# A change to a kernel

A Trainium2 kernel in Tile. Each change is traced through the code before it is run; then its result is given, and at the end why.

## The inputs

From the reference program:

~~~python
D_MODEL = 1024
BATCH = 1
SEQ = 256
DEPTH = 1
HEAD_DIM = 64
ROT_DIM = HEAD_DIM // 4
ROPE_THETA = 500000.0
QBLK = 128
DA_HEADS = 4
DA_V_DIM = 2 * HEAD_DIM
DA_QK_W = DA_HEADS * 2 * HEAD_DIM
DA_V_W = DA_HEADS * DA_V_DIM
DIL_PAIRS = ((128, 1), (512, 4), (2048, 16))
DIL_GROUPS = len(DIL_PAIRS)
DIL_HEADS = 8
DIL_W = DIL_HEADS * HEAD_DIM
IN_COLS = 2 * DA_QK_W + DA_V_W + 3 * DIL_GROUPS * DIL_W + 2 * D_MODEL
N_EXPERTS = 32
TOP_K = 4
D_FF = D_MODEL
SWIGLU_ALPHA = 1.702
SWIGLU_LIMIT = 7.0
MOE_BLK = 128
DN_ALPHA = (2 * DEPTH) ** 0.25
DN_BETA = (8 * DEPTH) ** -0.25
EPS = 1e-5
kernel_name = "hybrid_diffattn_dilated_moe_deepnorm"
_drawn_inputs = setup_inputs
def setup_inputs(seed: int = 0) -> dict:
    key = jax.random.key(seed)
    ks = jax.random.split(key, 24)
    f32 = jnp.float32
    L = DEPTH
    def nrm(k, shape, scale):
        return jax.random.normal(k, shape, f32) * scale
    return {
        "x": nrm(ks[0], (BATCH, SEQ, D_MODEL), 1.0),
        "w_in": nrm(ks[1], (L, D_MODEL, IN_COLS), D_MODEL ** -0.5),
        "b_gate": nrm(ks[2], (L, 2 * D_MODEL), 0.02),
        "lam_q1": nrm(ks[3], (L, HEAD_DIM), 0.1),
        "lam_k1": nrm(ks[4], (L, HEAD_DIM), 0.1),
        "lam_q2": nrm(ks[5], (L, HEAD_DIM), 0.1),
        "lam_k2": nrm(ks[6], (L, HEAD_DIM), 0.1),
        "subln_g": 1.0 + nrm(ks[7], (L, DA_V_DIM), 0.02),
        "w_oa": nrm(ks[8], (L, DA_V_W, D_MODEL), DA_V_W ** -0.5),
        "w_ob": nrm(ks[9], (L, DIL_W, D_MODEL), DIL_W ** -0.5),
        "w_o": nrm(ks[10], (L, D_MODEL, D_MODEL), DN_BETA * D_MODEL ** -0.5),
        "ln1_g": 1.0 + nrm(ks[11], (L, D_MODEL), 0.02),
        "ln1_b": nrm(ks[12], (L, D_MODEL), 0.02),
        "w_router": nrm(ks[13], (L, D_MODEL, N_EXPERTS), D_MODEL ** -0.5),
        "b_router": nrm(ks[14], (L, N_EXPERTS), 0.01),
        "w_gu": nrm(ks[15], (L, N_EXPERTS, D_MODEL, 2 * D_FF), D_MODEL ** -0.5),
        "b_gu": nrm(ks[16], (L, N_EXPERTS, 2 * D_FF), 0.02),
        "w_down": nrm(ks[17], (L, N_EXPERTS, D_FF, D_MODEL), DN_BETA * D_FF ** -0.5),
        "b_down": nrm(ks[18], (L, N_EXPERTS, D_MODEL), 0.02),
        "ln2_g": 1.0 + nrm(ks[19], (L, D_MODEL), 0.02),
        "ln2_b": nrm(ks[20], (L, D_MODEL), 0.02),
    }
def setup_inputs(seed=0):
    import zlib
    import numpy as np
    out = dict(_drawn_inputs(seed))
    spreads = {}
    factors = {'b_gate': 7.744,
     'lam_q1': 4.492,
     'lam_k1': 3.65,
     'lam_q2': 8.0,
     'subln_g': 5.358,
     'b_router': 4.492,
     'b_gu': 8.0,
     'b_down': 6.44,
     'ln2_g': 2.835,
     'ln2_b': 2.949}
    for name, (base, spread) in spreads.items():
        noise = np.random.default_rng([zlib.crc32(name.encode()), seed]).standard_normal(out[name].shape)
        drawn = base * np.exp(spread * noise) if base else spread * noise
        out[name] = __import__('jax').numpy.asarray(drawn.astype(out[name].dtype))
    for name, factor in factors.items():
        out[name] = (out[name] * factor).astype(out[name].dtype)
    return out
~~~

## The kernel

This version passes the check below. Parts that the changes do not touch are left out, as marked.

~~~python
from contextlib import ExitStack
import concourse.bass as bass
import concourse.tile as tile
from concourse import mybir
from concourse._compat import with_exitstack
F32 = mybir.dt.float32
F32R = mybir.dt.float32r
BF = mybir.dt.bfloat16
I32 = mybir.dt.int32
U32 = mybir.dt.uint32
AF = mybir.ActivationFunctionType
OP = mybir.AluOpType
AX = mybir.AxisListType
PSUM = bass.MemoryType.PSUM
T = 256
D = 1024
NE = 32
ALPHA = 2.0 ** 0.25
EPS = 1e-5
LAMBDA_INIT = 0.2
NEG = -1e30
BLOCKS = {2: (64, 64), 3: (64, 64)}
BLOCKS.update({_r: (64,) for _r in (0, 1, *range(4, 18))})
BLOCKS.update({_r: (32,) for _r in range(18, NE)})
_by = {"d": [2, 3], "l": list(range(4, 18)), "s": list(range(18, NE))}
SCHED = [(r, BLOCKS[r]) for r in [0, 1] + [_by[x].pop(0) for x in "sssdsssdssllsllsllslllslllslls"]]
NST = 2
SEQUENCE = [(j, c) for j in (0, 1) for c in (0, 1)] + [(0, 4), (0, 5), (1, 2), (1, 3), (1, 4), (1, 5)]
SEQUENCE[2:2] = [(0, 2), (0, 3)]
for _j in range(2, NE):
    _out = [(_j - 1, 4), (_j - 1, 5)] if _j > 2 else []
    _end = [(_j, 2), (_j, 3)]
    SEQUENCE += [(_j, 0), (_j, 1)] + (_out + _end if _j < NE - 1 else _end + _out)
SEQUENCE += [(NE - 1, 4), (NE - 1, 5)]
RESIDUAL = 10
SLOT = 4112
AHEAD, PITCH = 3, 12
PARTS = (3, 6, 7, 8, 10, 12)
FILLS = [(5, 6, 1), (11, 7, 1), (12, 3, 1), (13, 2, 1), (17, 6, 1), (18, 1, 1), (18, 6, 1)]
DIL = """77 s00; 79 n00 s01; 81 n01; 82 s10; 83 t0; 84 n10 u0 s11; 86 n11 s20; 88 t1 n20 s21; 89 u1; 90 n21 s30;
    92 n30 s31; 94 n31; 98 o0; 99 t2; 100 u2 o1; 101 t3; 102 u3 o2; 103 o3"""
VCS = (("a", 0), ("a", 2), ("a", 4), ("a", 6)), (("a", 0), ("a", 0), ("v", 0), ("v", 0))
POOLS = (82, 85, 88, 91, 94, 95, 97, 99)
C_ID, C_IO = 0, 128
C_KEY, C_POS, C_CAP, C_IOE, C_FOLD = 256, 288, 320, 352, 384
C_KEYC, C_ECOL, C_NH = 416, 417, 418
C_IO32, C_SUM = 419, 547
NCONST = 611
C_TRI, C_CC, C_SS = 0, 128, 160
NFIRST = 192
@with_exitstack
def layer(ctx: ExitStack, tc: tile.TileContext, x_tok, x_t, wmix, b_gate, lam, subln, ln, lnc, w_r, b_r, *rest):
    nc = tc.nc
    EW = rest[0:4] + rest[8:10]
    more, mask0, w_mixed, (b_down, consts, first, masks, out) = rest[4], rest[5], rest[6:8] + rest[10:12], rest[12:]
    def bcast(ap):
        return bass.AP(tensor=ap.tensor, offset=ap.offset, ap=[[0, 128]] + [list(a) for a in ap.ap])
    cp = ctx.enter_context(tc.tile_pool(name="cp", bufs=1, side="left"))
    ringa = ctx.enter_context(tc.tile_pool(name="ringa", bufs=3, side="left"))
    xp = ctx.enter_context(tc.tile_pool(name="xp", bufs=1, side="right"))
    gp = ctx.enter_context(tc.tile_pool(name="gp", bufs=1, side="right"))
    xw = [ringa.tile([128, 4, 768], F32, tag="slot", name="xw") for _ in range(2)]
    for k0, k1 in ((0, 1), (1, 2), (2, 4), (4, 6), (6, 8)):
        nc.sync.dma_start(xw[k0 // 4][:, k0 % 4:k0 % 4 + k1 - k0], x_t[:, k0:k1])
    x1 = xp.tile([128, 2, D], F32)
    def wchunk(i):
        w = ringa.tile([128, SLOT], F32, tag="slot", name="w")
        nc.sync.dma_start(w[:, 0:4096], wmix[i - 1] if i < 16 else w_mixed[i - 16])
        return w
    wch = {1: wchunk(1)}
    cst = cp.tile([128, NCONST], F32)
    nc.sync.dma_start(cst[:, 0:C_IO32], consts)
    nc.sync.dma_start(cst[:, C_IO32:], more)
    ident = cst[:, C_ID:C_ID + 128]
    mhalf = cst[:, C_NH:C_NH + 1]
    lrow = cp.tile([32, 128], F32)
    nc.sync.dma_start(lrow, ln)
    tri = cp.tile([128, 128], BF)
    ones = cp.tile([128, 128], BF)
    man = ctx.enter_context(tc.manual_schedule())
    nc.vector.memset(ones, 1.0)
    mix = ExitStack()
    att = ExitStack()
    mp = mix.enter_context(tc.tile_pool(name="mp", bufs=1, side="right"))
    ws = mix.enter_context(tc.tile_pool(name="ws", bufs=4, side="right"))
    att2 = ExitStack()
    early = ctx.enter_context(tc.tile_pool(name="ringe", bufs=1, side="left"))
    ytile = gp.tile([128, SLOT], F32R, tag="g0", name="ytile")
    g4 = gp.tile([128, SLOT], F32, tag="g1", name="vgates")[:, 0:4096].rearrange("p (i f) -> p i f", i=2)
    ap = att.enter_context(tc.tile_pool(name="ap", bufs=1, side="left"))
    sc = att2.enter_context(tc.tile_pool(name="sc", bufs=2, side="right"))
    ps1s = ExitStack()
    ps1 = ps1s.enter_context(tc.tile_pool(name="ps1", bufs=1, space=PSUM))
    cs1 = ap.tile([128, NFIRST], F32)
    nc.sync.dma_start(cs1, first)
    msk = ap.tile([128, 896], F32)
    nc.sync.dma_start(msk[:, 0:256], mask0)
    nc.sync.dma_start(msk[:, 256:], masks)
    lamt = ap.tile([128, 4, 64], F32, name="lamt")
    slg = ap.tile([128, 128], F32, name="slg")
    nc.sync.dma_start(lamt.rearrange("p a d -> p (a d)"), bcast(lam))
    nc.sync.dma_start(slg, bcast(subln))
    def small(shape, name):
        return ws.tile(shape, F32, name=name, bufs=1)
    wr = small([128, 8, NE], "wr")
    brow = small([128, NE], "brow")
    csr = small([128, NE], "csr")
    wrg = small([128, 8, NE], "wrg")
    lg = small([128, 2, NE], "lg")
    lts = small([128, 128], "lts")
    eq = small([128, 2, 4, NE], "eq")
    bc = mp.tile([128, D], F32, tag="bc", name="bgate")
    def slots8(names, n):
        return [mp.tile([128, 2064], F32R, tag=f"a{i}", name=x)[:, 0:2048].rearrange("p (k t) -> p k t", k=n)
                for i, x in enumerate(names)]
    xh, xl = slots8(("xh", "xl"), 8)
    def split(h, l, src, engine=nc.vector):
        nc.scalar.copy(h, src)
        engine.tensor_tensor(l, src, h.bitcast(F32), op=OP.subtract)
    warm = ps1.tile([128, 128], F32, tag="s", name="warm", bufs=2)
    for i in range(31):
        nc.tensor.matmul(warm, ones, ones, start=i == 0, stop=i == 30)
    lsum = cp.tile([128, 4], F32)
    waiting = []
    def step(f):
        f()
        for d in waiting:
            d[0] -= 1
        due = [d for d in waiting if d[0] <= 0]
        waiting[:] = [d for d in waiting if d[0] > 0]
        for d in due:
            d[1]()
    def later(delay, f):
        waiting.append([delay, f])
    def drain():
        while waiting:
            waiting.pop(0)[1]()
    CH = [0, 1, 2, 3, 4, 6, 7, 9, 10, 5, 8, 11, 12, 16, 13, 14, 15, 17, 18, 19]
    SEQ = []
    for i in CH:
        SEQ += [(i, k, 0) for k in range(8)] if i < 16 else [(i, k, c) for c in range(2) for k in range(4)]
    parts, made = {}, [0]
    def fresh():
        h = ws.tile([128, 512], F32R, tag="wh", name="wh")
        l = ws.tile([128, 512], F32R, tag="wl", name="wl")
        return h, l
    def ahead(n):
        while made[0] < min(n, len(SEQ)):
            i, k, c = SEQ[made[0]]
            made[0] += 1
            if i == 0:
                split(xh[:, k], xl[:, k], xw[k // 4][:, k % 4, 0:T])
            if (i, c) == (19, 0):
                if k == 0:
                    w3.append(gp.tile([128, SLOT], F32R, tag="g1", name="w3"))
                hl = [w3[0][:, (2 * k + u) * 512:(2 * k + u) * 512 + 512] for u in range(2)]
            else:
                hl = fresh()
            if i == 0:
                src = xw[k // 4][:, k % 4, T:]
            elif i < 16:
                src = wch[i][:, k * 512:k * 512 + 512]
            else:
                src = wch[i][:, c * 2048 + k * 512:c * 2048 + k * 512 + 512]
            split(*hl, src, nc.gpsimd if made[0] - 1 in POOLS else nc.vector)
            parts[i, k, c] = hl
    w3 = []
    def tile_of(x, t):
        return x[..., t * 128:t * 128 + 128]
    def turn_of(x, t):
        return x[:, t:T:2]
    def classes(x):
        return x.rearrange("p (t c i) -> p c i t", t=2, c=4)
    def three(o, ah, al, hl, k, t, first, last, of=tile_of):
        h, l = of(ah[:, k], t), of(al[:, k], t)
        n = 0
        for o in o if isinstance(o, tuple) else (o,):
            cs = slice(n, n + o.shape[1])
            n = cs.stop
            nc.tensor.matmul(o, h, hl[0][:, cs], start=first, stop=False)
            nc.tensor.matmul(o, h, hl[1][:, cs], start=False, stop=False)
            nc.tensor.matmul(o, l, hl[0][:, cs], start=False, stop=last)
    def run(i, k, c, acc, ah, al, ka, first, last, of=tile_of):
        p = CH.index(i)
        s_ = SEQ.index((i, k, c)) % 8
        if s_ == (1 if p else 5) and p + 2 < len(CH):
            wch[CH[p + 2]] = wchunk(CH[p + 2])
        ahead(8 * p + s_ + 1 + AHEAD)
        def f():
            for t in range(2):
                three(acc[t], ah, al, parts[i, k, c], ka, t, first, last, of)
        step(f)
        for hook in hooks.get((p, s_), ()):
            hook()
    hooks = {}
    def at(p, s_, f):
        hooks.setdefault((p, s_), []).append(f)
    def proj(i, of=turn_of):
        acc = [ps1.tile([128, 512], F32, tag="acc", name="acc", bufs=4) for _ in range(2)]
        for k in range(8):
            run(i, k, 0, acc, xh, xl, k, k == 0, k == 7, of)
        return acc
    def proj_qk(i):
        acc = proj(i)
        stage[0] += 1
        q = qs[:, stage[0] % 2]
        for t in range(2):
            nc.scalar.copy(q[:, t], acc[t])
        qv = q.rearrange("p t (h e) -> p t h e", e=64)
        qT = ap.tile([128, 4, T], F32, tag="qkT", name="qT", bufs=6)
        def flip(t):
            p = ps1.tile([128, 4, 128], F32, tag="tp", name="tp", bufs=2)
            for c in range(4):
                nc.tensor.transpose(p[:, c], q[:, t, c * 128:c * 128 + 128], ident)
            nc.vector.tensor_copy(qT[:, :, t * 128:t * 128 + 128], p)
        for t in range(2):
            ra = ap.tile([128, 8, 16], F32, tag="ra", name="ra", bufs=2)
            rb = ap.tile([128, 8, 16], F32, tag="rb", name="rb", bufs=2)
            cc = cs1[:, C_CC + 16 * t:C_CC + 16 * t + 16][:, None, :].to_broadcast([128, 8, 16])
            s0 = cs1[:, C_SS + 16 * t:C_SS + 16 * t + 8][:, None, :].to_broadcast([128, 8, 8])
            s1 = cs1[:, C_SS + 16 * t + 8:C_SS + 16 * t + 16][:, None, :].to_broadcast([128, 8, 8])
            nc.gpsimd.tensor_tensor(ra, qv[:, t, :, 0:16], cc, op=OP.mult)
            nc.gpsimd.tensor_tensor(rb[:, :, 0:8], qv[:, t, :, 8:16], s0, op=OP.mult)
            nc.gpsimd.tensor_tensor(rb[:, :, 8:16], qv[:, t, :, 0:8], s1, op=OP.mult)
            nc.gpsimd.tensor_tensor(qv[:, t, :, 0:16], ra, rb, op=OP.add)
            later(3 + 2 * t, lambda t=t: flip(t))
        return qT
    def proj_v(i):
        acc = proj(i)
        v = vs[:, i > 2]
        for t in range(2):
            nc.scalar.copy(v[:, t], acc[t])
        return v
    def proj_vc(i, g):
        acc = proj(i, tile_of)
        for t in range(2):
            for u in range(2):
                eng, delay = VCS[g][2 * t + u]
                def out(t=t, u=u):
                    copy = nc.vector.tensor_copy if eng == "v" else nc.scalar.copy
                    copy(vc[g * 64:g * 64 + 64, 2 * t + u], acc[t][u * 64:u * 64 + 64])
                if delay:
                    later(delay, out)
                else:
                    out()
    def y_tile(i):
        return ytile[:, i * 2048:i * 2048 + 2048].rearrange("p (u k t) -> p u k t", u=2, k=4)
# ... lines 248 to 253 left out
    def lambdas():
        scr = ap.tile([128, 64], F32, tag="ya", name="scr", bufs=2)
        for j in range(2):
            nc.vector.tensor_tensor_reduce(scr, lamt[:, 2 * j], lamt[:, 2 * j + 1], scale=1.0, scalar=0.0,
                                           op0=OP.mult, op1=OP.add, accum_out=lsum[:, j:j + 1])
        nc.scalar.activation(lsum[:, 0:2], lsum[:, 0:2], AF.Exp)
        nc.vector.tensor_scalar(lsum[:, 2:3], lsum[:, 0:1], lsum[:, 1:2], LAMBDA_INIT, op0=OP.subtract, op1=OP.add)
        nc.vector.tensor_scalar(neglam, lsum[:, 2:3], -1.0, None, op0=OP.mult)
        nc.vector.tensor_scalar(slg, slg, 1.0 - LAMBDA_INIT, None, op0=OP.mult)
        nc.vector.tensor_copy(tri, cs1[:, C_TRI:C_TRI + 128])
    def head(h):
        e = sc.tile([128, 2, 384], F32, tag="e", name="e", bufs=2)
        st = sc.tile([128, 16], F32, tag="st", name="st")
        of, MASK = (slice(0, 128), slice(128, 384)), (msk[:, 256:384], msk[:, 0:256])
        def scores():
            s = [ps1.tile([128, 384], F32, tag="s", name="s", bufs=2) for _ in range(2)]
# ... lines 270 to 283 left out
        def difference():
            nc.vector.reciprocal(st[:, 12:16], st[:, 8:12])
            nc.vector.tensor_scalar(st[:, 14:16], st[:, 14:16], neglam, None, op0=OP.mult)
            for t in range(2):
                nc.vector.tensor_scalar(e[:, 1, of[t]], e[:, 1, of[t]], st[:, 14 + t:15 + t], None, op0=OP.mult)
                nc.vector.scalar_tensor_tensor(e[:, 0, of[t]], e[:, 0, of[t]], st[:, 12 + t:13 + t], e[:, 1, of[t]],
                                               op0=OP.mult, op1=OP.add)
        aT = sc.tile([128, 3, 128], F32, tag="pT", name="aT", bufs=2)
        yn = ap.tile([128, 2, 128], F32, tag="ya", name="yn", bufs=2)
        sq = sc.tile([128, 8], F32, tag="sq", name="sq")
        o = []
        def flip():
            p = ps1.tile([128, 3, 128], F32, tag="tp", name="tp", bufs=2)
            for k in range(3):
                nc.tensor.transpose(p[:, k], e[:, 0, k * 128:k * 128 + 128], ident)
            nc.scalar.copy(aT, p)
        def values():
            o.append(ps1.tile([128, 2, 128], F32, tag="s", name="o", bufs=2))
            for t in range(2):
                for k in range(1 + t):
                    nc.tensor.matmul(o[0][:, t], aT[:, t + k], va[:, k, h * 128:h * 128 + 128], start=k == 0, stop=k == t)
            for t in range(2):
                nc.scalar.activation(yn[:, t], o[0][:, t], AF.Square, accum_out=sq[:, t:t + 1])
        def norm():
            nc.vector.tensor_scalar(sq[:, 2:4], sq[:, 0:2], 1.0 / 128, EPS, op0=OP.mult, op1=OP.add)
            nc.gpsimd.tensor_tensor(sq[:, 4:6], sq[:, 2:4], mhalf.to_broadcast([128, 2]), op=OP.pow)
        def scaled():
            for t in range(2):
                nc.vector.scalar_tensor_tensor(yn[:, t], o[0][:, t], sq[:, 4 + t:5 + t], slg, op0=OP.mult, op1=OP.mult)
        def back():
            p = ps1.tile([128, 2, 128], F32, tag="tp", name="tp", bufs=2)
            for t in range(2):
                nc.tensor.transpose(p[:, t], yn[:, t], ident)
            split(ya[:, 0, h], ya[:, 1, h], p.rearrange("p a b -> p (a b)"))
# ... lines 318 to 321 left out
    SLOTS = ["e", "b", "b", "c", A, G0, A, A, "d", G1]
    NS = len(SLOTS)
    ITEMS = list(SEQUENCE)
    NORM = next(i for i in range(6 * (NE - 4), len(ITEMS)) if i % NS == SLOTS.index(G0))
    ITEMS.insert(NORM, "norm")
    chunks, src = {}, {}
    def slot(i, n):
        if i >= NORM + NS:
            i = NORM + 1 + (i - NORM - NS) % (NS - 1)
        s_ = SLOTS[i % NS]
        pool, tag = (rings[s_], "slot") if isinstance(s_, str) else s_
        return pool.tile([128, SLOT], F32, tag=tag, name="w")[:, 0:n]
    def sources(j, idx):
        if j < NST:
            return [e[j] for e in EW]
        e = bass.ds(nc.sync.value_load(idx, min_val=0, max_val=NE - 1), 1)
        return [w[e].rearrange("o p f -> (o p) f") for w in EW]
    filled, rings, ring = [0], {"e": early}, ExitStack()
    def pool(name, bufs, side, st=ring):
        return st.enter_context(tc.tile_pool(name=name, bufs=bufs, side=side, reuse_waits="tile"))
    def scores_done():
        att.close()
        rings["b"] = pool("ringb", 2, "left")
# ... lines 345 to 365 left out
        at(p, s_, lambda n=n: [fill() for _ in range(n)])
# ... lines 367 to 370 left out
    OFE = (slice(0, 256), slice(256, 640))
    def dilated_s(c, t):
        if t == 0:
            dil[c] = (sc.tile([128, 2, 640], F32, tag="e", name="ed", bufs=2),
                      sc.tile([128, 16], F32, tag="std", name="std", bufs=3))
        e, st = dil[c]
        n = 128 + 128 * t
        ss = [ps1.tile([128, n + 128], F32, tag="s", name="s", bufs=2) for _ in range(2)]
# ... lines 379 to 394 left out
    def dilated_n(c, t):
        e, st = dil[c]
        nc.vector.reciprocal(st[:, 12 + 2 * t:14 + 2 * t], st[:, 8 + 2 * t:10 + 2 * t])
        for j in range(2):
            nc.vector.tensor_scalar(e[:, j, OFE[t]], e[:, j, OFE[t]], st[:, 12 + 2 * t + j:13 + 2 * t + j], None,
                                    op0=OP.mult)
    def flips(c, js, ks):
        p = ps1.tile([128, len(js), len(ks), 128], F32, tag="tp", name="tp", bufs=2)
        for i, j in enumerate(js):
            for u, k in enumerate(ks):
                nc.tensor.transpose(p[:, i, u], dil[c][0][:, j, k * 128:k * 128 + 128], ident)
        to = dil[c, "T"][:, js[0]:js[-1] + 1, ks[0]:ks[-1] + 1]
        if js == (1,):
            nc.vector.tensor_copy(to, p)
        else:
            nc.scalar.copy(to, p)
    def dilated_t(c):
        dil[c, "T"] = sc.tile([128, 2, 5, 128], F32, tag="pT", name="eT", bufs=2)
        flips(c, (0, 1), (0, 1))
        flips(c, (0,), (2, 3, 4))
    def dilated_u(c):
        flips(c, (1,), (2, 3, 4))
    def dilated_o(c):
# ... lines 418 to 420 left out
        o = ps1.tile([128, 2, 128], F32, tag="s", name="o", bufs=2)
# ... lines 422 to 432 left out
    lncol = cp.tile([128, 2, 8], F32, name="lncol")
    def inputs():
        nc.sync.dma_start(bc, bcast(b_gate[0:D]))
        nc.sync.dma_start(x1, x_tok)
        nc.sync.dma_start(wr, w_r)
        nc.sync.dma_start(lncol, lnc)
        nc.sync.dma_start(brow, bcast(b_r))
    def router_sums():
        nc.gpsimd.tensor_tensor(wrg, wr, lncol[:, 0][:, :, None].to_broadcast([128, 8, NE]), op=OP.mult)
        p = ps1.tile([2, NE], F32, tag="s", name="gb", bufs=2)
# ... lines 443 to 446 left out
        def rows():
            p = ps1.tile([128, 2, NE], F32, tag="s", name="bw", bufs=2)
            for i in range(2):
                nc.tensor.matmul(p[:, i], ident[0:2, i:i + 1].to_broadcast([2, 128]), gb, start=True, stop=True)
            nc.vector.tensor_scalar(csr, p[:, 0], -1.0, None, op0=OP.mult)
            nc.vector.tensor_tensor(brow, brow, p[:, 1], op=OP.add)
# ... lines 453 to 457 left out
    at(8, 2, router_sums)
    for one in DIL.split(";"):
        i, *what = one.split()
        at(int(i) // 8, int(i) % 8, lambda what=what: [dilated[w[0]](*[int(a) for a in w[1:]]) for w in what])
# ... lines 462 to 466 left out
    def proj_gate(g, bc):
        acc = proj(12 + g)
        if not g:
            gates.extend(g4[:, i].rearrange("p (c n) -> p c n", c=4) for i in range(2))
        for t in range(2):
            to = acc[t] if g == 1 else gates[t][:, g]
            nc.vector.tensor_tensor(to, acc[t], bc[:, (g % 2) * 512:(g % 2) * 512 + 512], op=OP.add)
            nc.scalar.activation(to, to, AF.Tanh, scale=0.5)
        if g == 1:
            for t in range(2):
                y = gates[t][:, 1]
                nc.vector.scalar_tensor_tensor(y, acc[t], 1.0, y, op0=OP.add, op1=OP.mult)
    def accs():
        a = [[ps1.tile([128, 512], F32, tag="acc", name="acc", bufs=4) for _ in range(2)] for _ in range(2)]
        return [[a[c][t] for c in range(2)] for t in range(2)]
    m = [x.rearrange("p (u k) t -> p u k t", u=2) for x in slots8(("m0", "m1"), 8)]
    def gated(b, c, acc):
# ... lines 484 to 486 left out
        def flip(t):
            p = ps1.tile([128, 4, 128], F32, tag="tp", name="tp", bufs=2)
            for k in range(4):
                nc.tensor.transpose(p[:, k], gates[t][:, 2 + c, k * 128:k * 128 + 128], ident)
            ts = slice(t * 128, t * 128 + 128)
            h = m[c][:, 0, :, ts]
            nc.scalar.activation(h, p, AF.Copy, scale=0.5)
            nc.vector.scalar_tensor_tensor(m[c][:, 1, :, ts], p, 0.5, h.bitcast(F32), op0=OP.mult, op1=OP.subtract)
# ... lines 495 to 499 left out
    def gated_product(b, yy):
        acc = accs()
        for c in range(2):
            for k in range(4):
                run(16 + b, k, c, [acc[t][c] for t in range(2)], yy[:, 0], yy[:, 1], k, k == 0, k == 3)
            if (b, c) != (0, 1):
                gated(b, c, acc)
            else:
                nc.scalar.copy(gates[0][:, 1], acc[0][1])
                nc.vector.tensor_copy(gates[1][:, 1], acc[1][1])
# ... lines 510 to 513 left out
    wk0 = pool("wk0", 1, "left")
    bc2 = wk0.tile([128, D], F32, tag="xg0", name="bgate")
# ... lines 516 to 522 left out
    acc[1][1] = acc[1][1][:, 0:256], ps1.tile([128, 256], F32, tag="s", name="acc", bufs=2)
# ... lines 524 to 526 left out
    top = cp.tile([128, 2, 8], F32)
    tix = cp.tile([128, 2, 8], U32)
    mkb = cp.tile([128, 2, NE], BF)
    io32 = cst[:, C_IOE:C_IOE + NE]
    rg = cp.tile([128, 4, NE], F32)
    zT0 = mp.tile([128, 2, 4, 128], F32, tag="bc", name="zT0")
    oh0 = wk0.tile([128, 2, 64 * NST], F32, tag="oh", name="oh0")
    mvs = [(cp.tile([128, 2 + t, 6], F32, name=f"bns{t}"),
            cp.tile([128, 5], F32, tag="mv", name="mv", bufs=2)) for t in range(2)]
    def normed(t, c0, c1, o):
        zs = x1[:, t, c0:c1]
        nc.vector.scalar_tensor_tensor(zs, zs, ALPHA, o, op0=OP.mult, op1=OP.add)
        nc.vector.bn_stats(mvs[t][0][:, (c0 + 256) // 512 if c0 < 768 else 2], x1[:, t, c0:c1])
    def norm_end(stt, mv):
        nc.vector.bn_aggr(mv[:, 0:2], stt)
        nc.vector.tensor_scalar(mv[:, 2:3], mv[:, 1:2], EPS, None, op0=OP.add)
        nc.gpsimd.tensor_tensor(mv[:, 3:4], mv[:, 2:3], mhalf, op=OP.pow)
    def norm_shift(mv):
        nc.vector.scalar_tensor_tensor(mv[:, 4:5], mv[:, 0:1], -1.0, mv[:, 3:4], op0=OP.mult, op1=OP.mult)
    def norm_rows(t):
        mv = mvs[t][1]
        for c in range(2):
            z = x1[:, t, c * 512:c * 512 + 512]
            nc.scalar.activation(z, z, AF.Identity, bias=mv[:, 4:5], scale=mv[:, 3:4])
    def flip_rows(t, k0, n, zT):
        p = ps1.tile([128, n, 128], F32, tag="tp", name="tp", bufs=2)
        for k in range(n):
            nc.tensor.transpose(p[:, k], x1[:, t, (k0 + k) * 128:(k0 + k) * 128 + 128], ident)
        nc.scalar.copy(zT, p)
        return zT
    lp = ps1.tile([128, 4, NE], F32, tag="s", name="lp", bufs=2)
    def into(i, l, r, start=False):
        nc.tensor.matmul(lp[:, i], l, r, start=start, stop=True, skip_group_check=True)
    def logits(lt, zT, k0):
        for k in range(zT.shape[1]):
            o = lt[32 * k:32 * k + 32, :]
            nc.tensor.matmul(o, wrg[:, k0 + k], zT[:, k], start=k0 == 0, stop=k0 > 0, skip_group_check=True)
    def logits_end(t, zT=None, k0=8):
        into(t, lts, cst[:, C_FOLD:C_FOLD + NE], t == 0)
        for k in range(k0, 8):
            into(t, zT[:, k], wrg[:, k])
    def top4(t):
        mv = mvs[t][1]
        nc.vector.scalar_tensor_tensor(lg[:, t], csr, mv[:, 0:1], lp[:, t], op0=OP.mult, op1=OP.add)
        nc.vector.scalar_tensor_tensor(lg[:, t], lg[:, t], mv[:, 3:4], brow, op0=OP.mult, op1=OP.add)
        nc.vector.max(top[:, t], lg[:, t])
        nc.vector.max_index(tix[:, t], top[:, t], lg[:, t])
        nc.vector.tensor_tensor(eq[:, t], io32[:, None, :].to_broadcast([128, 4, NE]),
                                tix[:, t, 0:4][:, :, None].to_broadcast([128, 4, NE]), op=OP.is_equal)
        with nc.allow_low_precision("zeros and ones"):
            nc.vector.tensor_reduce(mkb[:, t], eq[:, t].rearrange("p j e -> p e j"), axis=AX.X, op=OP.add)
    def ranks(t):
        if t:
            into(3, ones, mkb[:, 0])
        into(2 + t, tri, mkb[:, t])
    def places(t):
        nc.vector.scalar_tensor_tensor(rg[:, t], lp[:, 2 + t], 1.0, mkb[:, t], op0=OP.add, op1=OP.mult)
        nc.vector.tensor_tensor(oh0[:, t].rearrange("p (j i) -> p j i", j=NST),
                                cst[:, C_IO:C_IO + 64][:, None, :].to_broadcast([128, NST, 64]),
                                rg[:, t, 0:NST][:, :, None].to_broadcast([128, NST, 64]), op=OP.is_equal)
    def first_rows(t, ks):
        for k in ks:
            nc.tensor.matmul(xg0p[k % 4][:, k // 4], x1[:, t, k * 128:k * 128 + 128], oh0[:, t],
                             start=t == 0 and k < 4, stop=t == 1, skip_group_check=True)
    def first_out(k):
        g, b = lncol[:, 0, k:k + 1], lncol[:, 1, k:k + 1]
        if k % 2:
            nc.scalar.activation(xg0[:, k], xg0p[k % 4][:, k // 4], AF.Identity, bias=b, scale=g)
        else:
            nc.vector.tensor_scalar(xg0[:, k], xg0p[k % 4][:, k // 4], g, b, op0=OP.mult, op1=OP.add)
    assert not waiting
    ahead(len(SEQ))
    def w_o(t, c, ks, h=None):
        for k in ks:
            hl = parts[19, k, c]
            o = acc[t][c]
            if h is not None:
                o, hl = o[h], [x[:, h * 256:h * 256 + 256] for x in hl]
            three(o, m[1][:, 0], m[1][:, 1], hl, k, t, False, k == 3)
    zT1 = wk0.tile([128, 8, 128], F32, tag="xg0", name="zT1")
# ... lines 607 to 616 left out
    lt = ps1.tile([128, 128], F32, tag="acc", name="lt", bufs=4)
# ... lines 618 to 629 left out
    lt = ps1.tile([128, 128], F32, tag="acc", name="lt", bufs=4)
# ... lines 631 to 642 left out
    xg0p = [ps1.tile([128, 2, 128], F32, tag="acc", name="xgp0", bufs=4) for _ in range(4)]
# ... lines 644 to 651 left out
    xg0 = wk0.tile([128, 8, 64 * NST], F32, tag="xg0", name="xg0")
# ... lines 653 to 655 left out
    def second_rows(k):
        first_rows(1, [k])
        first_out(k)
# ... lines 659 to 662 left out
    def spread(which, i):
        p = ps1.tile([128, 512], F32, tag="tp", name="lnp", bufs=2)
        for q in range(4):
            r = 16 * which + 4 * i + q
            nc.tensor.matmul(p[:, q * 128:q * 128 + 128], ident[0:32, r:r + 1].to_broadcast([32, 128]), lrow,
                             start=True, stop=True)
        return p
    def norm_spread():
        w = chunks["norm"]
        for i in range(4):
            later(3 + 3 * i, lambda i=i: nc.scalar.copy(w[:, i * 512:i * 512 + 512], spread(1, i)))
    def onehot(rank, oh):
        for t in range(2):
            nc.vector.tensor_scalar(oh[:, t], cst[:, C_IO:C_IO + oh.shape[2]], rank[t], None, op0=OP.is_equal)
    def weighted(rank, gate, n=64):
        og = wk.tile([128, 2, 128], F32, tag="og", name="og")
# ... lines 679 to 681 left out
        ogT = wk.tile([128, 2, 128], F32, tag="ogT", name="ogT", bufs=3)
        def flip():
            p = ps1.tile([128, 2, 128], F32, tag="tp", name="ogp", bufs=2)
            for t in range(2):
                nc.tensor.transpose(p[:, t], og[:, t], ident)
            nc.scalar.copy(ogT, p)
# ... lines 688 to 690 left out
    def gather(oh, n):
        xgs.append(xgs.pop(0))
        xg = xgs[-1][0].tile([128, 8, 128], F32, tag=xgs[-1][1], name="xg")
        def half(k):
            p = ps1.tile([128, 4, 128], F32, tag="tp", name="xgp", bufs=2)
# ... lines 696 to 712 left out
    def bias_of(w):
        bias = cp.tile([128, 16], F32, tag="bgu", name="bgu", bufs=3)
        nc.gpsimd.tensor_copy(bias, w[:, 4096:SLOT])
        return bias
    def expert_in(ws_, xg, at_, w, n, done, between=None):
        g = ps1.tile([128, 512], F32, tag="s", name="gu", bufs=2)
        m = 64 // w
        def some(k):
            for i in range(2 * m):
                e, u = divmod(i, 2)
                o = ((k + e) % 4 * 2 + u) * 512
                nc.tensor.matmul(g[i * w:i * w + w, :], xg[:, k + e, at_:at_ + w], ws_(2 * n + k // 4)[:, o:o + 512],
                                 start=k == 0, stop=k + m == 8)
# ... lines 726 to 732 left out
    def expert_in_end(bias, g, n, w, act, delay):
        bias = bias.rearrange("p (c n u) -> p c n u", n=2, u=2)[:, :, n]
        gt = wk.tile([128, 512], F32, tag="gt", name="gt", bufs=3)
        nc.scalar.copy(gt, g)
        def flip():
            p = ps1.tile([128, 4, 2, w], F32, tag="tp", name="gup", bufs=2)
# ... lines 739 to 744 left out
            h = wk.tile([128, 4, 2, w], F32, tag="h", name="h")
# ... lines 746 to 753 left out
    def back(d, ogT, cs, ended=None, delay=2):
        dn = wk.tile([128, 512], F32, tag="gt", name="ds_", bufs=3)
        nc.scalar.copy(dn[:, cs], d)
        def add():
            for t in range(2):
                for n in range(2):
                    rs = slice(n * 64, n * 64 + 64)
                    add_to_y(ogT[rs, t], dn[rs, cs], t, n, cs)
                if ended:
                    ended(t, cs)
        later(delay, add)
    def expert_out(ws_, act, ogT, w, done, last=False):
        m = 64 // w
        def some(d, k, cs):
            q = slice(cs.start // 256, cs.stop // 256)
            for i in range(2 * m):
                n, e = divmod(i, m)
                of = ws_(4 + (k + e) // 4).rearrange("p (q k n c) -> p k n q c", q=2, k=4, n=2)
                nc.tensor.matmul(d[i * w:i * w + w, :].rearrange("p (q c) -> p q c", c=256), act[:, k + e],
                                 of[:, (k + e) % 4, n, q], start=k == 0, stop=k + m == 8, skip_group_check=True)
        for cs in [slice(0, 256), slice(256, 512)] if last else [slice(0, 512)]:
            d = ps1.tile([128, cs.stop - cs.start], F32, tag="s", name="dn", bufs=2)
            for k in range(0, 8, m):
                step(lambda: some(d, k, cs))
                if done and cs.stop == 512 and (k + m) % 4 == 0:
                    done(4 + k // 4)
            back(d, ogT, cs, last_norm if last else None, 0 if cs.start else 2)
    y = [[ps1.tile([128, 512], F32, tag="acc", name="y", bufs=4) for _ in range(2)] for _ in range(2)]
    touched = set()
    def add_to_y(lhs, rhs, t, n, cs=slice(0, 512)):
        nc.tensor.matmul(y[t][n][:, cs], lhs, rhs, start=(t, n) not in touched, stop=False, skip_group_check=True)
        touched.add((t, n))
    def cols(a, k, j):
        return [a[:, k + t, j:j + 1] for t in range(2)]
    def rank(j, b):
        if b == 0:
            return cols(rgs, 0, j)
        r = cp.tile([128, 2], F32, tag="rk", name="rk", bufs=4)
        nc.vector.tensor_scalar(r, rgs[:, 0:2, j], 64.0 * b, None, op0=OP.subtract)
        return [r[:, t:t + 1] for t in range(2)]
    key = cp.tile([128, NE], F32)
    col = cp.tile([NE, 4], F32)
    cmp = cp.tile([NE, NE], F32)
    perm = cp.tile([NE, NE], F32)
    oc = cp.tile([128, 2, NE], F32)
    order = cp.tile([128, NE], I32)
    gw = cp.tile([128, 2, 4], F32)
    gs = cp.tile([128, 8], F32)
    rgT = cp.tile([NE, 4, 128], F32)
    rgs = cp.tile([128, 4, NE], F32)
    cap = cst[:, C_CAP:C_CAP + NE]
    cums = cp.tile([128, 2, 1 + NE], F32)
    cum = cums[:, 1]
    nov = cp.tile([128, 1], I32)
    cnt = cp.tile([128, 1], F32)
    def sort_a():
        p = ps1.tile([128, 2, NE], F32, tag="tp", name="cn", bufs=2)
        nc.tensor.matmul(p[:, 0], ones, mkb[:, 0], start=True, stop=False)
        nc.tensor.matmul(p[:, 0], ones, mkb[:, 1], start=False, stop=True)
        nc.tensor.matmul(p[0:NE, 1, 0:1], mkb[:, 0], ones[:, 0:1], start=True, stop=False)
        nc.tensor.matmul(p[0:NE, 1, 0:1], mkb[:, 1], ones[:, 0:1], start=False, stop=True)
        nc.vector.scalar_tensor_tensor(key, p[:, 0], 32.0, cst[:, C_KEY:C_KEY + NE], op0=OP.mult, op1=OP.add)
        nc.vector.tensor_copy(col[:, 3:4], p[0:NE, 1, 0:1])
        nc.vector.tensor_scalar(col[:, 0:1], col[:, 3:4], 32.0, cst[0:NE, C_KEYC:C_KEYC + 1], op0=OP.mult, op1=OP.add)
        nc.vector.tensor_scalar(cmp, key[0:NE], col[:, 0:1], None, op0=OP.is_gt)
        nc.vector.tensor_reduce(col[:, 1:2], cmp, axis=AX.X, op=OP.add)
        nc.vector.tensor_scalar(perm, cst[0:NE, C_POS:C_POS + NE], col[:, 1:2], None, op0=OP.is_equal)
    def sort_b():
        p = ps1.tile([128, 2, NE], F32, tag="tp", name="po", bufs=2)
        nc.tensor.matmul(p[:, 0], cst[0:NE, C_ECOL:C_ECOL + 1].to_broadcast([NE, 128]), perm, start=True, stop=True)
        nc.tensor.matmul(p[:, 1], col[:, 3:4].to_broadcast([NE, 128]), perm, start=True, stop=True)
        nc.vector.tensor_copy(oc, p)
        nc.vector.tensor_copy(order, oc[:, 0])
    def gates_of_four():
        nc.vector.tensor_scalar(gs[:, 0:2], top[:, :, 0], -1.0, None, op0=OP.mult)
        for t in range(2):
            nc.scalar.activation(gw[:, t], top[:, t, 0:4], AF.Exp, bias=gs[:, t:t + 1], accum_out=gs[:, 2 + t:3 + t])
        nc.vector.reciprocal(gs[:, 4:6], gs[:, 2:4])
        for t in range(2):
            nc.vector.tensor_scalar(gw[:, t], gw[:, t], gs[:, 4 + t:5 + t], None, op0=OP.mult)
            nc.vector.tensor_tensor(eq[:, t], eq[:, t], gw[:, t][:, :, None].to_broadcast([128, 4, NE]), op=OP.mult)
            nc.vector.tensor_reduce(rg[:, 2 + t], eq[:, t].rearrange("p j e -> p e j"), axis=AX.X, op=OP.add)
    def sort_c():
        p = ps1.tile([NE, 4, 128], F32, tag="tp", name="prt", bufs=2)
        for j in range(4):
            nc.tensor.transpose(p[:, j], rg[:, j], ident)
        nc.vector.tensor_copy(rgT, p)
    def sort_d():
        p = ps1.tile([128, 4, NE], F32, tag="tp", name="prs", bufs=2)
        for j in range(4):
            nc.tensor.matmul(p[:, j], rgT[:, j], perm, start=True, stop=True)
        nc.vector.tensor_copy(rgs, p)
    def scale_rows():
        def part(c, i):
            rows_done.append((c, i))
            p = spread(0, 2 * i + c)
            for t in range(2):
                z = x1[:, t, c * 512:c * 512 + 512]
                nc.vector.tensor_tensor(z, z, p, op=(OP.mult, OP.add)[i])
        for c in range(2):
            for i in range(2):
                later(4 + 4 * c + 2 * i, lambda c=c, i=i: part(c, i))
    def overflow():
        ov = wk.tile([128, 4, NE], F32, tag="h", name="ov")
        nc.gpsimd.tensor_tensor(ov[:, 0], oc[:, 1], cap, op=OP.subtract)
        nc.gpsimd.tensor_scalar(ov[:, 1], ov[:, 0], 0.0, None, op0=OP.is_gt)
        for m in range(1, 4):
            nc.gpsimd.tensor_scalar(ov[:, 2], ov[:, 0], 64.0 * m, None, op0=OP.is_gt)
            nc.gpsimd.tensor_tensor(ov[:, 1], ov[:, 1], ov[:, 2], op=OP.add)
        nc.gpsimd.memset(cums, 0.0)
        nc.gpsimd.tensor_copy(cums[:, 0, 1:], ov[:, 1])
        for m in range(5):
            s = 1 << m
            a, b = cums[:, m % 2], cums[:, (m + 1) % 2]
            nc.gpsimd.tensor_copy(b[:, 1:1 + s], a[:, 1:1 + s])
            nc.gpsimd.tensor_tensor(b[:, 1 + s:], a[:, 1 + s:], a[:, 1:1 + NE - s], op=OP.add)
        nc.gpsimd.tensor_copy(nov, cum[:, NE:NE + 1])
        nc.gpsimd.memset(cnt, 0.0)
    while filled[0] < NS:
        fill()
    later(3, sort_a)
    later(1, gates_of_four)
    later(6, sort_b)
    later(7, sort_c)
    later(8, sort_d)
    later(8, overflow)
    blocks = [(j, b) for j, (_, ns) in enumerate(SCHED) for b in range(len(ns))]
    place = {(j, 0): (xg0, 64 * j) for j in range(NST)}
    def prepare(j):
        for b in range(len(SCHED[j][1])):
            if (j, b) not in place:
                oh = wk0.tile([128, 2, 128], F32, tag="oh", name="oh")
                n, found = 0, {}
                for jb in blocks[blocks.index((j, b)):]:
                    w = SCHED[jb[0]][1][jb[1]]
                    if n + w > 128:
                        break
                    onehot(rank(*jb), oh[:, :, n:n + w])
                    found[jb] = n
                    n += w
                xg = gather(oh, n)
                place.update({jb: (xg, k) for jb, k in found.items()})
    def residual(n):
        bdn = wk.tile([NE, 512], F32, tag="gt", name="bdn", bufs=3)
        nc.scalar.dma_start(bdn, b_down[:, n * 512:n * 512 + 512])
        aid = wk0.tile([128, 128], F32, tag="oh", name="aid")
        nc.vector.tensor_scalar(aid, ident, ALPHA, None, op0=OP.mult)
        for t in range(2):
            later(2 + t, lambda t=t: add_to_y(aid, x1[:, t, n * 512:n * 512 + 512], t, n))
        for t in range(2):
            later(6 + t, lambda t=t: add_to_y(rgT[:, 2 + t], bdn, t, n))
    stt = [cp.tile([128, 4, 6], F32, tag="bns2", name="bns2", bufs=2) for _ in range(2)]
    mv = [cp.tile([128, 5], F32, tag="mv", name="mv", bufs=2) for _ in range(2)]
    def last_norm(t, cs):
        q = cs.start // 256
        for n in range(2):
            nc.vector.bn_stats(stt[t][:, 2 * n + q], y[t][n][:, cs])
        if q == 1:
            norm_end(stt[t], mv[t])
            if t == 0:
                nc.gpsimd.tensor_scalar(mv[0][:, 4:5], mv[0][:, 0:1], mv[0][:, 3:4], -1.0, op0=OP.mult, op1=OP.mult)
    order_left = [x for x in ITEMS if x != "norm"]
    consumed = set()
    def done(j, c):
        consumed.add((j, c))
        while order_left and order_left[0] in consumed:
            order_left.pop(0)
            fill()
    acts, ogTs, biases = {}, {}, {}
    def way_in(j, n):
        ns = SCHED[j][1]
        if n == 0:
            biases[j] = bias_of(chunks[j, 0])
            acts[j] = [wk.tile([128, 8, w], F32, tag="act", name="act", bufs=3) for w in ns]
        for b, w in enumerate(ns):
            g = expert_in(lambda c: chunks[j, c], *place[j, b], w, n, (lambda c: done(j, c)) if b == len(ns) - 1 else None,
                          second_rows if j + n == 0 else None)
            expert_in_end(biases[j], g, n, w, acts[j][b], 2)
    def way_out(j):
        ns = SCHED[j][1]
        for b, w in enumerate(ns):
            expert_out(lambda c: chunks[j, c], acts[j][b], ogTs[j][b], w,
                       (lambda c: done(j, c)) if b == len(ns) - 1 else None, j == NE - 1)
    for j, (_, ns) in enumerate(SCHED):
        if RESIDUAL <= j < RESIDUAL + 2:
            residual(j - RESIDUAL)
        if j == NE - 3:
            norm_spread()
        if j + 1 < NE:
            prepare(j + 1)
        if j == RESIDUAL - 1:
            scale_rows()
        way_in(j, 0)
        if j == NE - 1:
            way_in(j, 1)
        if j:
            way_out(j - 1)
        ogTs[j] = [weighted(rank(j, b), cols(rgs, 2, j), w) for b, w in enumerate(ns)]
        if j < NE - 1:
            way_in(j, 1)
    drain()
    lnt = chunks["norm"]
    n_over = nc.values_load(nov[0:1, 0:1], min_val=0, max_val=48)
    with tc.If(n_over > 0):
        with tc.For_i(0, n_over, 1):
            sel = wk.tile([128, 3, NE], F32, tag="og", name="sel")
            val = cp.tile([128, 8], F32, tag="val", name="val")
            ei = cp.tile([128, 1], I32, tag="ei", name="ei")
            nc.vector.tensor_scalar(sel[:, 0], cum[:, 1:], cnt, None, op0=OP.is_gt)
            nc.vector.tensor_scalar(sel[:, 1], cum[:, 0:NE], cnt, None, op0=OP.is_le)
            nc.vector.tensor_tensor(sel[:, 0], sel[:, 0], sel[:, 1], op=OP.mult)
            nc.vector.tensor_scalar(sel[:, 1], cum[:, 0:NE], cnt, -64.0, op0=OP.subtract, op1=OP.mult)
            nc.vector.tensor_tensor(sel[:, 1], sel[:, 1], cap, op=OP.add)
            for i, row in enumerate([oc[:, 0], sel[:, 1], rgs[:, 0], rgs[:, 1], rgs[:, 2], rgs[:, 3]]):
                nc.vector.tensor_tensor_reduce(sel[:, 2], sel[:, 0], row, scale=1.0, scalar=0.0, op0=OP.mult,
                                               op1=OP.add, accum_out=val[:, i:i + 1])
            nc.vector.tensor_copy(ei, val[:, 0:1])
            for t in range(2):
                nc.vector.tensor_scalar(val[:, 2 + t:3 + t], val[:, 2 + t:3 + t], val[:, 1:2], None, op0=OP.subtract)
            sr = sources(NE, ei[0:1, 0:1])
            w12 = []
            for c in range(6):
                w12.append(slot(len(ITEMS) + c, 4096 if c else SLOT))
                nc.sync.dma_start(w12[c], sr[c])
            oh = wk0.tile([128, 2, 128], F32, tag="oh", name="oh")
            rk = [val[:, 2 + t:3 + t] for t in range(2)]
            onehot(rk, oh[:, :, 0:64])
            ogT = weighted(rk, [val[:, 4 + t:5 + t] for t in range(2)])
            xg = gather(oh, 64)
            drain()
            act = wk.tile([128, 8, 64], F32, tag="act", name="act", bufs=3)
            bias = bias_of(w12[0])
            for n in range(2):
                expert_in_end(bias, expert_in(w12.__getitem__, xg, 0, 64, n, None), n, 64, act, 1)
            expert_out(w12.__getitem__, act, ogT, 64, None)
            drain()
            nc.vector.tensor_scalar(cnt, cnt, 1.0, None, op0=OP.add)
    way_out(NE - 1)
    drain()
    def out_piece(t, c0, c1):
        nc.sync.dma_start(out[t, :, c0:c1], x1[:, t, c0:c1])
    h, g, b = x1[:, 0, 0:512], lnt[:, 0:512], lnt[:, D:D + 512]
    nc.scalar.activation(h, y[0][0], AF.Identity, bias=mv[0][:, 4:5], scale=mv[0][:, 3:4])
    nc.gpsimd.tensor_tensor(h, h, g, op=OP.mult)
    nc.gpsimd.tensor_tensor(h, h, b, op=OP.add)
    for t, c in ((0, 1), (1, 0), (1, 1)):
        h = x1[:, t, c * 512:c * 512 + 512]
        nc.vector.scalar_tensor_tensor(h, y[t][c], mv[t][:, 0:1], lnt[:, c * 512:c * 512 + 512], op0=OP.subtract,
                                       op1=OP.mult)
        for u in range(1 + t * c):
            n = 512 >> t * c
            c0 = c * 512 + u * n
            h = x1[:, t, c0:c0 + n]
            nc.vector.scalar_tensor_tensor(h, h, mv[t][:, 3:4], lnt[:, D + c0:D + c0 + n], op0=OP.mult, op1=OP.add)
            out_piece(t, c0, c0 + n)
        if (t, c) == (1, 0):
            out_piece(0, 0, 512)
    ex.close()
    ps1s.close()
    ring.close()
def _layout(inputs):
    import numpy as np
    tok = np.arange(T)
    order = np.argsort(tok // 128 * 128 + tok % 4 * 32 + tok % 128 // 4)
    x = inputs["x"][0][order]
    a = {"x_tok": x.reshape(2, 128, D).transpose(1, 0, 2), "x_t": x.reshape(2, 128, 8, 128).transpose(3, 2, 1, 0).reshape(128, 8, T)}
    w_in = inputs["w_in"][0].reshape(8, 128, 16, 512).transpose(2, 1, 0, 3).reshape(16, 128, 4096)
    a["x_t"] = np.concatenate([a["x_t"], w_in[0].reshape(128, 8, 512)], axis=2)
    a["wmix"] = w_in[1:]
    def half(w):
        return w.reshape(4, 128, 2, 512).transpose(1, 2, 0, 3).reshape(128, 4096)
    w_o = inputs["w_o"][0]
    a["wg6"], a["wg7"] = half(inputs["w_oa"][0]), half(inputs["w_ob"][0])
    a["wd2"], a["wd3"] = half(w_o[:512]), half(w_o[512:])
    a["b_gate"] = inputs["b_gate"][0]
    a["lam"] = np.concatenate([inputs[n][0] for n in ("lam_q1", "lam_k1", "lam_q2", "lam_k2")])
    a["subln"] = inputs["subln_g"][0]
    a["ln"] = np.stack([np.concatenate([inputs[f"ln{i}_g"][0], inputs[f"ln{i}_b"][0]]) for i in (1, 2)])
    a["ln"] = a["ln"].reshape(32, 128)
    a["lnc"] = np.stack([inputs["ln1_g"][0].reshape(8, 128).T, inputs["ln1_b"][0].reshape(8, 128).T], axis=1)
    a["w_r"] = inputs["w_router"][0].reshape(8, 128, NE).transpose(1, 0, 2)
    a["b_r"] = inputs["b_router"][0]
    gu = inputs["w_gu"][0].reshape(NE, 2, 4, 128, 2, 2, 512).transpose(0, 5, 1, 3, 2, 4, 6).reshape(NE, 4, 128, 4096)
    bias = inputs["b_gu"][0].reshape(NE, 2, 2, 4, 128).transpose(0, 4, 3, 2, 1).reshape(NE, 128, 16)
    a["wg0"] = np.concatenate([gu[:, 0], bias], axis=2)
    for c in range(1, 4):
        a[f"wg{c}"] = gu[:, c]
    dn = inputs["w_down"][0].reshape(NE, 2, 4, 128, 2, 2, 256).transpose(1, 0, 3, 5, 2, 4, 6).reshape(2, NE, 128, 4096)
    for c in range(2):
        a[f"wd{c}"] = dn[c]
    a["b_down"] = inputs["b_down"][0]
    c = np.zeros((128, NCONST), np.float32)
    f = np.zeros((128, NFIRST), np.float32)
    p = np.arange(128)
    c[:, C_ID:C_ID + 128] = np.eye(128)
    c[:, C_IO:C_IO + 128] = p % 64 + 1
    c[:, C_IO32:C_IO32 + 128] = p % 32 + 1
    c[:, C_SUM:C_SUM + 64] = p[:, None] % 64 == p[None, :64]
    f[:, C_TRI:C_TRI + 128] = p[:, None] < p[None, :]
    c[:, C_IOE:C_IOE + NE] = p[:NE]
    freq = np.float32(500000.0) ** (-np.arange(0, 16, 2, dtype=np.float32) / np.float32(16))
    ang = order.astype(np.float32)[:, None] * freq.astype(np.float32)[None, :]
    cos, sin = np.cos(ang).reshape(2, 128, 8), np.sin(ang).reshape(2, 128, 8)
    for t in range(2):
        f[:, C_CC + 16 * t:C_CC + 16 * t + 16] = np.concatenate([cos[t], cos[t]], axis=1)
        f[:, C_SS + 16 * t:C_SS + 16 * t + 16] = np.concatenate([-sin[t], sin[t]], axis=1)
    e = np.arange(NE)
    key = (31 - e) + np.where(e < NST, 65536.0 * (NST - e), 0.0)
    c[:, C_KEY:C_KEY + NE] = key
    c[:NE, C_KEYC] = key
    c[:NE, C_ECOL] = e
    c[:, C_POS:C_POS + NE] = [r for r, _ in SCHED]
    c[:, C_NH] = -0.5
    c[:, C_FOLD:C_FOLD + NE] = p[:, None] % NE == p[None, :NE]
    c[:, C_CAP:C_CAP + NE] = [sum(n) for _, n in SCHED]
    a["consts"], a["wg4"], a["first"] = c[:, 0:C_IO32], c[:, C_IO32:], f
    m = np.full((128, 896), NEG, np.float32)
    q = order.reshape(2, 128, 1)
    k = order.reshape(1, T)
    of_class = np.stack([order.reshape(2, 4, 32)[:, c].T.reshape(64) for c in np.arange(128) // 32])
    m[:, 0:256][k <= q[1]] = 0.0
    for t, n, c in ((0, 128, 256), (1, 256, 512)):
        m[:, c:c + n][(k <= q[t])[:, :n] & (q[t] - k <= 128)[:, :n]] = 0.0
        for g, dilation in ((0, 4), (1, 16)):
            m[:, c + n + 64 * g:c + n + 64 * g + 64][(of_class <= q[t]) & ((q[t] - of_class) % dilation == 0)] = 0.0
    a["wg5"], a["masks"] = m[:, 0:256], m[:, 256:]
    return a, order
_ARGS = ["x_tok", "x_t", "wmix", "b_gate", "lam", "subln", "ln", "lnc", "w_r", "b_r"] + [
    f"wg{c}" for c in range(8)] + [f"wd{c}" for c in range(4)] + ["b_down", "consts", "first", "masks"]
def kernel(**inputs):
    import numpy as np
    import concourse.bacc as bacc
    from concourse.bass_utils import run_bass_kernel_spmd
    laid, order = _layout({k: np.asarray(v) for k, v in inputs.items()})
    nc = bacc.Bacc("TRN2", target_bir_lowering=False, num_devices=1)
    arrays, args = {}, []
    for name in _ARGS:
        a = np.ascontiguousarray(laid[name])
        arrays[f"in_{name}_dram"] = a
        args.append(nc.dram_tensor(f"in_{name}_dram", a.shape, mybir.dt.from_np(a.dtype), kind="ExternalInput").ap())
    args.append(nc.dram_tensor("out_0_dram", (2, 128, D), F32, kind="ExternalOutput").ap())
    with tile.TileContext(nc) as tc:
        layer(tc, *args)
    r = run_bass_kernel_spmd(nc, [arrays], core_ids=[0])
    got = np.asarray(r.results[0]["out_0_dram"]).reshape(T, D)
    res = np.empty_like(got)
    res[order] = got
    return res.reshape(1, T, D)
~~~

## The check

Each version is built for the chip and then run in the instruction-level simulator with its race detector on. The run must end, and the outputs must be finite and agree with the reference within bounds. A version can fail by a data race, a semaphore race, a deadlock, NaN or inf, wrong values, a read of memory that it has not written, or a refusal by the build. The simulator fills memory that was never written with NaN and refuses most reads of bytes that still belong to an earlier tile. Tile gives a tile its slot at its first write; tiles of one tag take their slots in the order in which the code first writes them, while other ready work may be reordered; a deadlock over slots is found when the kernel is built.

## Change 1, to the kernel above

~~~diff
--- before.py
+++ after.py
@@ -23,7 +23,7 @@
 BLOCKS.update({_r: (64,) for _r in (0, 1, *range(4, 18))})
 BLOCKS.update({_r: (32,) for _r in range(18, NE)})
 _by = {"d": [2, 3], "l": list(range(4, 18)), "s": list(range(18, NE))}
-SCHED = [(r, BLOCKS[r]) for r in [0, 1] + [_by[x].pop(0) for x in "sssdsssdssllsllsllslllslllslls"]]
+SCHED = [(r, BLOCKS[r]) for r in [0, 1] + [_by[x].pop(0) for x in "ssdssdllsllsllsllsllsllsllssss"]]
 NST = 2
 SEQUENCE = [(j, c) for j in (0, 1) for c in (0, 1)] + [(0, 4), (0, 5), (1, 2), (1, 3), (1, 4), (1, 5)]
 SEQUENCE[2:2] = [(0, 2), (0, 3)]
~~~

### Trace

1. The single hunk replaces the 30-letter string in `SCHED`. It permutes which expert has widths (64,64), (64,) or (32,) at positions 2 to 31. This feeds `C_POS` and `C_CAP`, the groups made in `prepare`, tags "oh" and the `xgs` slots, "act", "ogT" and "rk", and the number of `step` calls per expert. No shape, pool or semaphore is edited directly.

2. Does the string still drain `_by` exactly? New: ss d ss d, then seven "ll" with six single s between them, then ssss. That gives s = 2+2+6+4 = 14, l = 14, d = 2. The old one has 14, 14, 2. No pop from an empty list occurs, and all ranks 0 to 31 appear once.

3. Do host constants follow? `C_POS` is `[r for r, _ in SCHED]` and `C_CAP` is `[sum(n) for _, n in SCHED]`. `perm`, `oc` and `rgs` therefore use the new order, and `cap` matches its expert. Values stay consistent.

4. Groups from `if n + w > 128: break`, with positions 2 s, 3 s, 4 d, 5 s, 6 s, 7 d, 8 l, 9 l, 10 s, 11 l, 12 l, 13 s, 14 l:
   - (2),(3),(4,0) = 128
   - (4,1),(5),(6) = 128
   - (7,0),(7,1) = 128
   - (8),(9) = 128
   - (10),(11) = 96, as 12 would make 160
   - (12),(13) = 96
   - the last is (28) to (31) = 128.

5. Is a double block split over two gathers harmful? (4,0) sits at column 64 of the first group, and (4,1) at 0 of the second. `way_in` passes `*place[j, b]` per block, and `rank` subtracts 64 for b = 1. The second gather is made at j = 3, while the first stays live until `way_in(4, 1)`. The third comes at j = 6. Two live groups at most, as with contiguous groups elsewhere.

6. Do "act" slots (bufs=3) suffice? At j = 4: one from j = 3 plus two. At j = 5: two plus one. At j = 7 and 8 the same. Doubles are never adjacent, so three is the peak. `way_out(j - 1)` after only four steps of an s is a spacing that positions 2, 3, 4 of the old string also have.

7. `scale_rows` runs at j = 9. Old and new both call `prepare(10)` there with a fresh group, so the hidden halves of `gather` keep their order against the delayed parts. Position 9, an l, gives 8 + 8 + 8 steps, enough for the longest delay of 10.

8. Tag "oh" of `wk0` has one slot: `wk0 = pool("wk0", 1, "left")`. `residual` takes it too: `aid = wk0.tile([128, 128], F32, tag="oh", name="aid")`. Its readers are postponed: `later(2 + t, lambda t=t: add_to_y(aid, ...))`. Can an `oh` be first written between? Old order: 10 s, 11 s, 12 l form one group of 128, prepared at j = 9. So `prepare(11)` at j = 10 and `prepare(12)` at j = 11 make nothing, and both `aid` tiles are undisturbed.

9. New order at j = 10: `residual(0)`, then `prepare(11)`; position 11 is already placed, so nothing happens. At j = 11: `residual(1)` writes `aid` on VectorE and queues two matmuls at delays 2 and 3. No step runs. Then `prepare(12)` finds (12, 0) unplaced, takes `oh = wk0.tile([128, 2, 128], ...)` and calls `onehot` at once. This first write needs the sole slot, still held by `aid`, whose two reads have not yet been written in the code.

10. Can order rescue it? The section is under `tc.manual_schedule()`, so the written order is the intended one. The slot frees only after the `add_to_y` reads, which come after `onehot`. On the engines, VectorE, a strict FIFO by the Trainium skill's TensorE page, would stop at `onehot` until TensorE has both `aid` matmuls behind it. The delays of the gather halves are left out. A half issued before the second `aid` matmul would wait for `oh` and close a cycle on TensorE too; a later one would leave only the slot demand in written order. Whether the builder accepts that demand is not printed.

11. Remaining places: "gt" holds `bdn` for seven steps. At j = 11 an l now has eight steps before its `gt`, so pressure is lower. `norm_spread` at j = 29 keeps its longest delay of 12 within the steps left before `drain`. The tail ssss makes no gather after j = 27.

12. Weighing: arithmetic, placement and capacities hold. The standing fault is the single "oh" slot at j = 11, demanded by `oh` before the reads that release `aid`. It depends on no data and should show as a slot deadlock when the kernel is built. The remaining doubt is the hidden gather delays and builder tolerance.

Verdict before the run: it deadlocks (chance of passing: 17 in 100).

### Result

The version deadlocked.

~~~text
DeadlockException: Deadlock detected!
Tile oh_4657 (needed by I-4658, InstTensorScalarPtr from kernel.py::676) is waiting for a slot of tag 'oh' (without tag= or offset=, a tile's tag is its name) of pool 'wk0' (bufs=1); all of that tag's slots are held by aid_4655.
Tile w_4709 (needed by I-4710, InstDMACopy from kernel.py::363) is waiting for a slot of tag 'slot' of pool 'ringa' (bufs=3); all of that tag's slots are held by w_4479, w_4514, w_4524.
If the tiles on a line above must be live at the same time, raise bufs= for their tag or give some of them another tag.
  line 1095, in kernel: with tile.TileContext(nc) as tc:
~~~

## Trying a fix

Step 9 already found it. `oh_4657`, needed at line 676 (`onehot`), waits for tag "oh" of `wk0`, bufs=1, held by `aid_4655` from the second `residual`. `w_4709` waits in `ringa`, likely because its three holders' reads stand behind the stall. `residual` must run only where `prepare` makes no group.

~~~diff
--- before.py
+++ after.py
@@ -936,6 +936,6 @@
                        (lambda c: done(j, c)) if b == len(ns) - 1 else None, j == NE - 1)
     for j, (_, ns) in enumerate(SCHED):
-        if RESIDUAL <= j < RESIDUAL + 2:
-            residual(j - RESIDUAL)
+        if j in (RESIDUAL, RESIDUAL + 2):
+            residual((j - RESIDUAL) // 2)
         if j == NE - 3:
             norm_spread()
~~~

The new groups (10,11), (12,13) and (14,15) are made at j = 9, 11 and 13, so j = 10 and 12 call prepare without taking oh. The first aid is read within 3 of the 16 steps of j = 10. Before the second aid, j = 11 gives 8 + 4 + 8 steps for the gather of 12, probably ample. "gt" gets the second `bdn` at an l, with eight steps before its next tile. The left-out gather delays and a second hidden fault late in the order remain the risks. Chance of passing: 84 in 100.

The patched version passed the check.

The pass confirms that moving the second `residual` away from the `prepare` that makes a group clears the deadlock; the patched version was not run on a chip. It cures the fault and keeps the new string whole; only the second `residual` moves, from j = 11 to j = 12. "must run only where `prepare` makes no group" is too strong: a tag of its own for `aid`, if the pool has room for it, would keep `aid` and `oh` apart too. The step counts and gather delays rested on left-out lines.

## Why change 1 failed

The rule comes from the stated check: tiles of one tag are first written in code order, and each takes its slot at that write. Outside an `If`, `Switch`, loop, `tc.block()` or `tile_critical` section, a single-slot tag is therefore safe where every read and write of its holder is written in the code before the next tile's first write. A reader written after it deadlocks when that reader, or work ahead of it on its engine, can only run behind the waiting write.

In the original kernel positions 10, 11 and 12 (32 + 32 + 64 = 128) formed one group made at j = 9, so both `aid` tiles had "oh" to themselves until their queued reads came.

On a chip. The build stops while the instructions are being ordered, so no program exists and nothing reaches a chip.

The trace in hindsight. The trace's verdict was right. Step 9 decided it, resting on step 4's sum of 96 and step 8's account of the old group of 128. Step 10's remark on the gather halves rested on left-out lines of `gather`. Steps 6, 7 and 11 took step counts from the partly left-out `expert_in`. The build refused this order, but the message does not show step 10's cycle on TensorE through work ahead of the `aid` matmuls. Step 12 named the same tag and build-time stop as the message; its position, j = 11, follows from the code, as the message prints no position. The patched version's pass agrees with that position, and no fault in the rest of the new order showed behind it.

To carry over. When a reordering changes how blocks are packed into shared tiles, recompute at which iteration each group is made, and check whether a single-slot tag is first-written there while another tile of that tag still has its readers queued for later. If so, those readers must be able to run without anything that stands behind that write.
